# A change to a kernel

A Trainium2 kernel in Tile. Each change is traced through the code before it is run; then its result is given, and at the end why.

## The inputs

From the reference program:

~~~python
D_MODEL = 1024
BATCH = 1
SEQ = 512
DEPTH = 1
A_HEADS = 8
A_GROUPS = 2
A_HPG = A_HEADS // A_GROUPS
HEAD_DIM = 64
A_WIDTH = A_HEADS * HEAD_DIM
KV_WIDTH = A_GROUPS * HEAD_DIM
CMP_BLOCK = 32
CMP_STRIDE = 16
CMP_HIDDEN = 128
SLC_BLOCK = 64
SLC_TOP_N = 16
WINDOW = 512
Q_BLOCK = 128
ROPE_THETA = 10000.0
FORCE_SCORE = 1e30
B_HEADS = 4
B_KDIM = 128
B_VDIM = 128
B_FWIDTH = B_HEADS * B_KDIM
B_WIDTH = B_HEADS * B_VDIM
CHUNK = 64
NORM_EPS = 1e-5
IN_SPLITS = (A_WIDTH,
             6 * KV_WIDTH,
             A_HEADS * 3,
             A_WIDTH,
             B_FWIDTH,
             B_FWIDTH,
             B_WIDTH,
             B_WIDTH,
             D_MODEL,
             D_MODEL)
IN_WIDTH = sum(IN_SPLITS)
SPLIT_POINTS = tuple(int(v) for v in np.cumsum(IN_SPLITS)[:-1])
kernel_name = "nsa_hgrn2_gated_parallel_deepnorm"
_drawn_inputs = setup_inputs
def setup_inputs(seed: int = 0) -> dict:
    key = jax.random.key(seed)
    ks = jax.random.split(key, 20)
    beta = (8 * DEPTH) ** -0.25
    nrm = lambda k, shape, s: jax.random.normal(k, shape, jnp.float32) * s
    return {
        "x": nrm(ks[0], (BATCH, SEQ, D_MODEL), 1.0),
        "w_in": nrm(ks[1], (DEPTH, D_MODEL, IN_WIDTH), D_MODEL ** -0.5),
        "b_in": nrm(ks[2], (DEPTH, IN_WIDTH), 0.01),
        "pe_cmp_k": nrm(ks[3], (DEPTH, CMP_BLOCK, HEAD_DIM), 0.1),
        "w_cmp_k1": nrm(ks[4], (DEPTH, CMP_BLOCK * HEAD_DIM, CMP_HIDDEN), (CMP_BLOCK * HEAD_DIM) ** -0.5),
        "w_cmp_k2": nrm(ks[5], (DEPTH, CMP_HIDDEN, HEAD_DIM), CMP_HIDDEN ** -0.5),
        "pe_cmp_v": nrm(ks[6], (DEPTH, CMP_BLOCK, HEAD_DIM), 0.1),
        "w_cmp_v1": nrm(ks[7], (DEPTH, CMP_BLOCK * HEAD_DIM, CMP_HIDDEN), (CMP_BLOCK * HEAD_DIM) ** -0.5),
        "w_cmp_v2": nrm(ks[8], (DEPTH, CMP_HIDDEN, HEAD_DIM), CMP_HIDDEN ** -0.5),
        "hgrn_lb_logits": nrm(ks[9], (DEPTH + 1, B_FWIDTH), 0.1),
        "hgrn_norm_g": 1.0 + nrm(ks[10], (DEPTH, B_WIDTH), 0.01),
        "w_branch_a": nrm(ks[11], (DEPTH, A_WIDTH, D_MODEL), beta * A_WIDTH ** -0.5),
        "w_branch_b": nrm(ks[12], (DEPTH, B_WIDTH, D_MODEL), beta * B_WIDTH ** -0.5),
        "w_out": nrm(ks[13], (DEPTH, D_MODEL, D_MODEL), beta * D_MODEL ** -0.5),
        "ln_g": 1.0 + nrm(ks[14], (DEPTH, D_MODEL), 0.01),
        "ln_b": nrm(ks[15], (DEPTH, D_MODEL), 0.01),
    }
def setup_inputs(seed=0):
    import zlib
    import numpy as np
    out = dict(_drawn_inputs(seed))
    spreads = {}
    factors = {'b_in': 8.0,
     'pe_cmp_k': 8.0,
     'w_cmp_k1': 8.0,
     'w_cmp_k2': 8.0,
     'pe_cmp_v': 8.0,
     'w_cmp_v1': 5.123,
     'w_cmp_v2': 4.009,
     'hgrn_lb_logits': 8.0,
     'hgrn_norm_g': 8.0,
     'w_branch_a': 2.974,
     'ln_g': 5.75,
     'ln_b': 5.727}
    for name, (base, spread) in spreads.items():
        noise = np.random.default_rng([zlib.crc32(name.encode()), seed]).standard_normal(out[name].shape)
        drawn = base * np.exp(spread * noise) if base else spread * noise
        out[name] = __import__('jax').numpy.asarray(drawn.astype(out[name].dtype))
    for name, factor in factors.items():
        out[name] = (out[name] * factor).astype(out[name].dtype)
    return out
~~~

## The kernel

This version passes the check below. Parts that the changes do not touch are left out, as marked.

~~~python
from contextlib import ExitStack
import numpy as np
import concourse.bass as bass
import concourse.tile as tile
from concourse import mybir
from concourse._compat import with_exitstack
F32 = mybir.dt.float32
F32R = mybir.dt.float32r
I32 = mybir.dt.int32
AF = mybir.ActivationFunctionType
ALU = mybir.AluOpType
AX = mybir.AxisListType
S = 512
DM = 1024
P = 128
KT = DM // P
# ... lines 17 to 23 stand in the diff
    0, 512, 1280, 1304, 1816, 2328, 2840, 3352, 3864, 4888)
C_END = 5912
_COLS = {"kcmp": C_KV, "vcmp": C_KV + 128, "kslc": C_KV + 256, "v0": C_KV + 384,
         "kwin": C_KV + 512, "v1": C_KV + 640}
# ... lines 28 to 34 stand in the diff
NB = 4 + len(M_TILES)
NV, PV = 256 + 24, 320
BRANCH = [("b", 0), ("b", 2), ("b", 4), ("a", 0), ("a", 2), ("b", 6), ("a", 4), ("a", 6)]
def _columns(name):
# ... lines 39 to 42 left out
O_LB = NB
O_NG = O_LB + 8
O_PEK = O_NG + 4
O_PEV = O_PEK + 16
# ... lines 47 to 57 stand in the diff
        for run in list(self.runs):
            if run[1] <= self.now:
                wait = next(run[0], None)
                if wait is None:
                    self.runs.remove(run)
                else:
                    run[1] = self.now + wait
        for work in self.late:
# ... lines 66 to 71 stand in the diff
@with_exitstack
def layer_kernel(ctx: ExitStack, tc: tile.TileContext, xT, xn, w0, wi, wf, wv, small, brow, consts,
                 w1, w2, wbr, wout, lng, lnb, out):
    nc = tc.nc
    V, A, G = nc.vector, nc.scalar, nc.gpsimd
    class T:
        @staticmethod
        def matmul(*a, **k):
            return tc.keep_in_program_order(nc.tensor.matmul(*a, **k))
        @staticmethod
        def transpose(*a, **k):
            return tc.keep_in_program_order(nc.tensor.transpose(*a, **k))
    def dma(o, i):
# ... lines 85 to 92 stand in the diff
    pst = ctx.enter_context(tc.tile_pool(name="pst", bufs=2, space=bass.MemoryType.PSUM))
    pso = ctx.enter_context(tc.tile_pool(name="pso", bufs=2, space=bass.MemoryType.PSUM))
    def T2(n=512, dt=F32):
# ... lines 96 to 101 stand in the diff
        return pa.tile([P, 512], F32, name="pa", tag="pa")
    def PS():
        return pss.tile([P, 512], F32, name="pss", tag="pss")
    def PT():
        return pst.tile([P, 512], F32, name="pst", tag="pst")
    def PO():
        return pso.tile([P, 512], F32, name="pso", tag="pso")
    def dma_act(o, i):
        tc.keep_in_program_order(A.dma_start(o, i))
    def act_set(name):
        return tc.keep_in_program_order(A.preload_act_table_set(name)).ins
    def split2(src, dst_hi, dst_lo):
        A.copy(dst_hi, src)
        V.tensor_tensor(dst_lo, src, dst_hi.bitcast(F32), ALU.subtract)
    first = T2(), T2()
    halves = slice(0, 256), slice(256, 512)
    for n in halves:
        dma(first[0][:, n], xT[:, 0, n])
        dma_act(first[1][:, n], w0[0][:, n])
# ... lines 121 to 123 left out
    warm = PO()
    for _ in range(7):
        T.matmul(warm[:, 0:128], zero, zero, start=True, stop=True)
    sml = cst.tile([P, O_END], F32, name="sml")
    con = cst.tile([P, K_SM], F32, name="con")
    xh, xl = [], []
    fps = [PO(), PO(), PS(), PS()]
    for kt in range(KT):
        xr, wr = first if kt == 0 else (T2(), T2())
        if kt:
            dma(xr, xT[:, kt])
            dma(wr, w0[kt])
        if kt == 4:
            dma(sml, small)
        h, l, wh, wl = T2(dt=F32R), T2(dt=F32R), T2(dt=F32R), T2(dt=F32R)
        xh.append(h)
        xl.append(l)
        if kt == 0:
            for n in halves:
                A.copy(h[:, n], xr[:, n])
                tc.keep_in_program_order(V.tensor_copy(wh[:, n], wr[:, n]))
                tc.keep_in_program_order(V.tensor_tensor(l[:, n], xr[:, n], h[:, n].bitcast(F32), ALU.subtract))
                tc.keep_in_program_order(V.tensor_tensor(wl[:, n], wr[:, n], wh[:, n].bitcast(F32), ALU.subtract))
            for i, j in ((0, 0), (1, 0), (0, 1), (1, 1)):
                for a, b in ((wh, h), (wh, l), (wl, h)):
                    for m in (2 * j, 2 * j + 1):
                        T.matmul(fps[m][:, halves[i]], a[:, 128 * m:128 * m + 128], b[:, halves[i]],
                                 start=i == 0 and a is wh and b is h, stop=False)
# ... lines 152 to 161 left out
    raws, parts = {}, {}
    def load(i):
        if i < len(order) and i not in raws:
            raws[i] = strm.tile([P, 1024], F32, name="wraw", tag="wraw")
            dma(raws[i], wf[i] if i < len(M_TILES) else wbr[i - len(M_TILES)])
    def split(i):
        if i < len(order) and i not in parts:
            hi = strm.tile([P, 1024], F32R, name="whi", tag="whi")
            lo = strm.tile([P, 1024], F32R, name="wlo", tag="wlo")
            split2(raws[i], hi, lo)
            parts[i] = hi, lo
    for i in range(3):
        load(i)
    smask, cosT, sinT, amask = [T2() for _ in range(4)]
    dma(con, consts[:, 0:K_SM])
    for i, t in enumerate((smask, cosT, sinT, amask)):
        dma(t, consts[:, K_SM + 512 * i:K_SM + 512 * i + 512])
    ident = con[:, K_ID:K_ID + 128]
# ... lines 180 to 184 left out
    ones = cst.tile([P, 32], F32, name="ones")
    G.memset(ones, 1.0 / 128.0)
    hbias = cst.tile([P, NB], F32, name="hbias")
    epst = cst.tile([P, 1], F32, name="epst")
    G.memset(epst, EPS)
    V.tensor_scalar(hbias, sml[:, 0:NB], 0.5, None, ALU.mult)
    attn_sb = [T2() for _ in range(4)]
    for t in attn_sb:
        G.memset(t, 0.0)
    kcB = cst.tile([P, 32], F32, name="kcB")
    vv = cst.tile([P, 4, 2, 256], F32R, name="vv")
    asum = cst.tile([P, 4, 512], F32, name="asum")
    vcB = cst.tile([P, 128], F32, name="vcB")
    split(0)
    sig_f = []
    for m in range(4):
        s = T2()
        A.activation(s, fps[m], AF.Sigmoid, bias=bias(m))
        sig_f.append(s)
    split(1)
    weave = _Weave()
    def proj(name):
        i = M_INDEX[name]
        load(i + 3)
        split(i + 2)
        hi, lo = parts[i]
        ps = PA()
        for kt in range(KT):
            if kt % 2 == 0:
                weave.tick()
            c = slice(128 * kt, 128 * kt + 128)
# ... lines 216 to 274 stand in the diff
        ps = PA()
        for kt in range(KT):
            if kt % 2 == 0:
                weave.tick()
            T.matmul(ps, xh[kt][:, c], wis[kt][0], start=kt == 0, stop=False)
            T.matmul(ps, xh[kt][:, c], wis[kt][1], start=False, stop=False)
            T.matmul(ps, xl[kt][:, c], wis[kt][0], start=False, stop=kt == KT - 1)
        v = T2()
        tc.keep_in_program_order(V.tensor_tensor(v, ps, bri, ALU.add))
        vi.append(v)
    vtail = []
    def split_vtail():
        for k in range(2):
            raw, hi, lo = T2(NV), T2(NV, F32R), T2(NV, F32R)
            dma(raw, wv[k])
            split2(raw, hi, lo)
            vtail.append((hi, lo))
    def proj_v():
        i = M_INDEX["v0"]
        load(i + 3)
        split(i + 2)
        load(i + 4)
        for tt in range(4):
            c = slice(128 * tt, 128 * tt + 128)
            ps = PA()
            for kt in range(KT):
                if kt % 4 == 0:
                    weave.tick()
                if kt < 6:
                    n = slice(PV * (kt % 3), PV * (kt % 3) + NV)
                    hi, lo = (t[:, n] for t in parts[i + kt // 3])
                else:
                    hi, lo = vtail[kt - 6]
                T.matmul(ps[:, 0:NV], xh[kt][:, c], hi, start=kt == 0, stop=False)
                T.matmul(ps[:, 0:NV], xh[kt][:, c], lo, start=False, stop=False)
                T.matmul(ps[:, 0:NV], xl[kt][:, c], hi, start=False, stop=kt == KT - 1)
            v = T2(NV)
            tc.keep_in_program_order(V.tensor_tensor(v, ps[:, 0:NV], brv, ALU.add))
            vd = vv[:, tt].rearrange("p b (g c) -> p b g c", c=64)
            v4 = v[:, 0:256].rearrange("p (b g c) -> p b g c", b=2, c=64)
            split2(v4, vd[:, :, 0:4:3], vd[:, :, 1:3])
            G.tensor_copy(gat[:, tt], v[:, 256:NV])
            vts.append(vv[:, tt])
        gates()
        split(i + 3)
    def silu_tile(name):
        ps, m = proj(name)
        s, dst = T2(), T2()
        A.activation(s, ps, AF.Sigmoid, bias=bias(m))
# ... lines 324 to 326 left out
        ps, m = proj(name)
        r = T2()
        A.activation(r, ps, AF.Identity, bias=bias(m))
# ... lines 330 to 333 left out
        ps = PT()
# ... lines 335 to 354 left out
    def hgrn(h):
# ... lines 356 to 365 left out
        eb, e1, e2 = T2(), T2(), T2()
# ... lines 367 to 388 left out
        ps = transpose4(e2, 3)
# ... lines 390 to 394 left out
        at = attn_sb[h]
# ... lines 396 to 405 left out
        st = T2()
# ... lines 407 to 424 left out
    def hgrn_norm():
        while len(osq) < 4:
            yield 1
        yield D["n0"]
        pm = PS()
# ... lines 430 to 432 left out
        V.tensor_scalar(rs, pm, EPS, None, ALU.add)
        yield D["n1"]
# ... lines 435 to 438 left out
        exps.append(act_set("exp_and_others"))
        rms = []
        for h in range(4):
            rms.append(T2())
            for b in range(4):
                dma(rms[h][32 * b:32 * b + 32], rs[32 * h:32 * h + 32])
            yield 3
        yield D["n2"] - 9
        for h in range(4):
            while "zb%d" % h not in zs:
                yield 1
            o = osq[h][0]
            G.tensor_tensor(o, o, rms[h], ALU.mult)
# ... lines 452 to 454 left out
            split2(o, *ob[h])
            yield 1
    def cmp_hidden(a, de):
        tt = T2()
        for g in range(2):
            for r in range(2):
                dma(tt[64 * r:64 * r + 64, 256 * g:256 * g + 256],
# ... lines 462 to 464 left out
        for t in mvv:
            G.memset(t[:, :, :, 31], 0.0)
        yield D["c0"]
        pe = sml[:, (O_PEK, O_PEV)[a]:(O_PEK, O_PEV)[a] + 16]
        ttv = tt.rearrange("p (g n e) -> p g n e", g=2, e=8)
        for jh in range(2):
            V.tensor_tensor(mvv[jh][:, :, :, 0:31], ttv[:, :, jh:jh + 31].rearrange("p g n e -> p e g n"),
                            pe[:, 8 * jh:8 * jh + 8].unsqueeze(2).unsqueeze(3).to_broadcast([P, 8, 2, 31]),
                            ALU.add)
        mvs[a] = mv
    mvs, ready = [None, None], set()
    def cmp_kv():
# ... lines 477 to 482 stand in the diff
                T.matmul(hp[64 * a:64 * a + 64, 0:128], mvs[a][j // 8][:, 64 * (j % 8):64 * (j % 8) + 64],
                         w1s[a][j // 4][:, 128 * (j % 4):128 * (j % 4) + 128], start=j == 0, stop=j == 15)
            if j == 7:
                yield 1
        he, hs = T2(128), T2(128)
        A.activation(he, hp[:, 0:128], AF.Exp, scale=-1.0)
        V.tensor_scalar(he, he, 1.0, None, ALU.add)
# ... lines 490 to 495 stand in the diff
        V.tensor_copy(hT[:, 0:64], ps[:, 0:64])
# ... lines 497 to 502 stand in the diff
            T.matmul(ps[:, 64 + 64 * g:128 + 64 * g], hT[:, 64 + 128 * g:192 + 128 * g], w2s[:, 128:192],
                     start=False, stop=g == 1)
        for g in range(2):
            V.tensor_copy(kcB[64 * g:64 * g + 64], ps[64 * g:64 * g + 64, 32 * g:32 * g + 32])
        A.copy(vcB, ps[:, 64:192])
        ready.add("cmp")
    gat = cst.tile([P, 4, 24], F32, name="gat")
    gv = gat.rearrange("p i (h b) -> p i h b", b=3)
    def gates():
        gflat = gat.rearrange("p i c -> p (i c)")
        A.activation(gflat, gflat, AF.Exp, scale=-1.0)
        V.tensor_scalar(gflat, gflat, 1.0, 2.0, ALU.add, ALU.mult)
        V.reciprocal(gflat, gflat)
        V.tensor_tensor(gv[:, :, :, 0], gv[:, :, :, 0], rvalid.unsqueeze(2).to_broadcast([P, 4, 8]), ALU.mult)
        ready.add("gates")
    def rope(raw):
        rot, r = T2(), T2()
        for b in range(4):
            dma(rot[32 * b:32 * b + 32], raw[32 * (b ^ 1):32 * (b ^ 1) + 32])
        V.tensor_tensor(r, raw, cosT, ALU.mult)
        return r, rot
    KH = cst.tile([P, 2, 512], F32R, name="kh")
    KL = cst.tile([P, 2, 512], F32R, name="kl")
    def keys(br, raw):
        r, rot = rope(raw)
        yield D["r0"]
        V.tensor_tensor(rot, rot, sinT, ALU.mult)
        V.tensor_tensor(r, r, rot, ALU.add)
        split2(r, KH[:, br], KL[:, br])
        ready.add("keys%d" % br)
    QAB = {}
    def queries(m, q):
        r, rot = rope(q)
        yield D["r0"]
        V.tensor_tensor(rot, rot, sinT, ALU.mult)
        V.tensor_tensor(r, r, rot, ALU.add)
        QAB[m] = T2(dt=F32R), T2(dt=F32R)
# ... lines 540 to 547 stand in the diff
                gs = slice(64 * g, 64 * g + 64)
                T.matmul(pg[g][32 * m:32 * m + 32], kcB[gs], qraw[m][gs], start=True, stop=True)
        sT = T2(), T2()
        A.copy(sT[0], pg[0])
        V.tensor_copy(sT[1], pg[1])
        yield D["p2"]
# ... lines 554 to 559 stand in the diff
        V.tensor_tensor(s.rearrange("p (i m n) -> p i m n", i=4, n=32),
                        ps.rearrange("p (i m n) -> p i m n", i=4, n=32),
                        cmask.unsqueeze(2).to_broadcast([P, 4, 4, 32]), ALU.add)
        mx = SM(16, "mx")
        V.tensor_reduce(mx, s3, AX.X, ALU.max)
        V.tensor_tensor(s3, s3, mx.unsqueeze(2).to_broadcast([P, 16, 32]), ALU.subtract)
        A.activation(s, s, AF.Exp, scale=0.125)
        yield D["p0"]
        while "gates" not in ready:
            yield 1
        V.tensor_reduce(mx, s3, AX.X, ALU.add)
        V.reciprocal(mx, mx)
        mxm = mx.rearrange("p (i m) -> p i m", i=4)
# ... lines 573 to 649 stand in the diff
                rows = slice(32 * m, 32 * m + 32)
                T.matmul(pc[m][64 * g:64 * g + 64], vcB[rows, 64 * g:64 * g + 64], PTc[g][rows],
# ... lines 652 to 747 stand in the diff
                yield 1
            r = asum[:, m]
            V.tensor_tensor(r, r, zs["za%d" % m], ALU.mult)
            oa[m] = T2(dt=F32R), T2(dt=F32R)
            split2(r, *oa[m])
            yield 1
    oa = [None] * 4
    vi, vts, wis = [], [], []
    bri, brv = T2(), T2(NV)
    dma(bri, brow[:, 0:512].to_broadcast([P, 512]))
    dma(brv, brow[:, 512:512 + NV].to_broadcast([P, NV]))
    qs = []
    for m in range(4):
        his = T4()
        for kt in (2 * m, 2 * m + 1):
            raw, hi, lo = T2(), his[:, kt % 2], T2(dt=F32R)
            dma(raw, wi[kt])
            split2(raw, hi, lo)
# ... lines 766 to 772 stand in the diff
            dma(w1s[a][j], w1[a, :, 512 * j:512 * j + 512])
    nat = act_set("natural_log_exp_and_others")
    with tc.issue_after(nat):
        lower_bounds()
        for h in range(4):
            k, lf = T2(), T2()
            fg = sig_f[h]
            V.tensor_scalar(fg, fg, oml[:, h:h + 1], lb[:, h:h + 1], ALU.mult, ALU.add)
            V.tensor_scalar(k, fg, -1.0, 1.0, ALU.mult, ALU.add)
            A.activation(lf, fg, AF.Ln)
            klf[h] = k, lf
    exps.append(act_set("exp_and_others"))
    def cmp_tile(a, name):
        ps, m = proj(name)
# ... lines 787 to 789 left out
        weave.start(cmp_hidden(a, de))
    qraw = []
    def q_tile(m):
        qraw.append(evac("q%d" % m))
        weave.start(queries(m, qraw[m]))
    for t in range(4):
        weave.start(hgrn(t), D["h0"])
        proj_i(t)
    for name in SEQ:
        if name[1:] == "cmp":
            cmp_tile("kv".index(name[0]), name)
            if name[0] == "v":
                weave.start(cmp_kv())
            continue
        if name[0] == "k":
            weave.start(keys(int(name == "kwin"), evac(name)))
            continue
        if name[0] == "q":
            m = int(name[1])
            if m == 0:
                split_vtail()
            q_tile(m)
            if m == 1:
# ... lines 813 to 825 stand in the diff
            A.activation(t, ps, AF.Tanh, bias=hbias[:, m:m + 1], scale=0.5)
        V.scalar_tensor_tensor(z, t, 1.0, z, ALU.add, ALU.mult)
        zs[name] = z
    wo, woraw = [], {}
    def load_out(kt):
        if 0 <= kt < 8:
            woraw[kt] = [T2(), T2()]
            for hf in range(2):
                dma(woraw[kt][hf], wout[kt, :, 512 * hf:512 * hf + 512])
    def minus_mean(src, scale=1.0):
        s = SM(2, "rsum")
        for hf in range(2):
            A.activation(src[hf], src[hf], AF.Identity, scale=scale, accum_out=s[:, hf:hf + 1])
        nm = SM(1, "nm")
        V.tensor_scalar(nm, s[:, 0:1], s[:, 1:2], -1.0 / DM, ALU.add, ALU.mult)
        return nm
# ... lines 842 to 844 left out
    def split_out(kt):
        hl = [(T2(dt=F32R), T2(dt=F32R)) for _ in range(2)]
        nm = wmean[kt]
        for raw, (hi, lo) in zip(woraw[kt], hl):
            A.activation(hi, raw, AF.Identity, bias=nm)
            V.scalar_tensor_tensor(lo, raw, nm, hi.bitcast(F32), ALU.add, ALU.subtract)
        wo.append(hl)
# ... lines 852 to 855 left out
            split_out(n)
        if 0 <= n + 1 < 8:
            mean_out(n + 1)
    gm = {}
# ... lines 860 to 866 stand in the diff
            out_ahead(2 * i + "ab".index(c) - 16)
    y, rb = [], {}
    lg, lbn = [T2(), T2()], [T2(), T2()]
    for n, (mix, m0) in enumerate(BRANCH):
        i = len(M_TILES) + n
        load(i + 3)
        split(i + 2)
        hi, lo = parts[i]
        if mix == "a" and m0 == 0:
            weave.drain()
        for m in (m0, m0 + 1):
            ps = (PA, PS)[m % 2]()
            for kt in range(4):
                if kt % 2 == 0:
                    weave.tick()
                o4 = (oa if mix == "a" else ob)[kt]
                c = slice(512 * (m - m0) + 128 * kt, 512 * (m - m0) + 128 * kt + 128)
                T.matmul(ps, hi[:, c], o4[0], start=kt == 0, stop=False)
                T.matmul(ps, hi[:, c], o4[1], start=False, stop=False)
                T.matmul(ps, lo[:, c], o4[0], start=False, stop=kt == 3)
            r = T2()
            V.scalar_tensor_tensor(r, gm["g%s%d" % (mix, m)], 1.0, ps, ALU.add, ALU.mult)
            if mix == "b":
                rb[m] = r
            else:
                V.tensor_tensor(r, r, rb[m], ALU.add)
                hl = T2(dt=F32R), T2(dt=F32R)
                split2(r, *hl)
                y.append(hl)
        out_ahead(n)
    for hf in range(2):
        n = slice(512 * hf, 512 * hf + 512)
# ... lines 899 to 905 stand in the diff
        nm = minus_mean(res[tt], ALPHA)
        for hf in range(2):
            A.activation(res[tt][hf], res[tt][hf], AF.Identity, bias=nm)
    eye, r2h, r2l = T2(128, F32R), T2(256, F32R), T2(256, F32R)
    rlast = res[3][1][:, 256:512]
    V.tensor_copy(eye, ident)
    A.activation(r2h, rlast, AF.Identity, scale=2.0)
    V.scalar_tensor_tensor(r2l, rlast, 2.0, r2h.bitcast(F32), ALU.mult, ALU.subtract)
    def outputs(ps, tt, hf, a, b):
        c = slice(128 * tt, 128 * tt + 128)
        for kt in range(8):
            hi, lo = wo[kt][hf]
            T.matmul(ps, y[kt][0][:, c], hi[:, a:b], start=kt == 0, stop=False)
            T.matmul(ps, y[kt][0][:, c], lo[:, a:b], start=False, stop=False)
            T.matmul(ps, y[kt][1][:, c], hi[:, a:b], start=False, stop=kt == 7)
            yield kt
    for tt in range(3):
        bst = SM(12, "bst")
        xr = res[tt]
        bank = (PT, PO, PA)[tt]
        pso_ = bank(), bank()
        runs = [outputs(pso_[hf], tt, hf, 0, 512) for hf in range(2)]
        if tt == 0:
            for _ in zip(*runs):
                pass
        for hf in range(2):
            for _ in runs[hf]:
                pass
            V.scalar_tensor_tensor(xr[hf], pso_[hf], 0.5, xr[hf], ALU.mult, ALU.add)
            V.bn_stats(bst[:, 6 * hf:6 * hf + 6], xr[hf])
            V.tensor_tensor(xr[hf], xr[hf], lg[hf], ALU.mult)
        ag = SM(2, "ag")
        V.bn_aggr(ag, bst[:, 0:12])
        rs = SM(1, "rs")
        with tc.issue_after(nat):
            A.activation(rs, ag[:, 1:2], AF.Sqrt, bias=epst)
        V.reciprocal(rs, rs)
        for hf in range(2):
            V.scalar_tensor_tensor(xr[hf], xr[hf], rs[:, 0:1], lbn[hf], ALU.mult, ALU.add)
            dma(out[128 * tt:128 * tt + 128, 512 * hf:512 * hf + 512], xr[hf])
    xr, ss, junk = res[3], SM(4, "ss"), T2()
    for u, (hf, a, b) in enumerate(((0, 0, 512), (1, 0, 256))):
        ps = PS()[:, 0:b - a]
        for _ in outputs(ps, 3, hf, a, b):
            pass
        V.scalar_tensor_tensor(xr[hf][:, a:b], ps, 0.5, xr[hf][:, a:b], ALU.mult, ALU.add)
        A.activation(junk[:, 0:b - a], xr[hf][:, a:b], AF.Square, accum_out=ss[:, u:u + 1])
        V.tensor_tensor(xr[hf][:, a:b], xr[hf][:, a:b], lg[hf][:, a:b], ALU.mult)
    V.tensor_scalar(ss[:, 0:1], ss[:, 0:1], 1.0 / DM, EPS, ALU.mult, ALU.add)
    V.scalar_tensor_tensor(ss[:, 1:2], ss[:, 1:2], 1.0 / DM, ss[:, 0:1], ALU.mult, ALU.add)
    ps = PT()[:, 0:256]
    run = outputs(ps, 3, 1, 256, 512)
    next(run)
    T.matmul(ps, eye, r2h, start=False, stop=False)
    T.matmul(ps, eye, r2l, start=False, stop=False)
    for _ in run:
# ... lines 962 to 967 left out
    for hf, a, b, store in ((0, 0, 512, dma), (1, 0, 256, dma_act), (1, 256, 512, dma)):
# ... lines 969 to 988 left out
def kernel(**inputs):
    import concourse.bacc as _bacc
    from concourse.bass_utils import run_bass_kernel_spmd as _run
# ... lines 992 to 995 left out
    w0 = np.ascontiguousarray(w[:, C_F:C_F + 512].reshape(8, 128, 512))
    wi = np.ascontiguousarray(w[:, C_I:C_I + 512].reshape(8, 128, 512))
    wf = np.zeros((len(M_TILES), 128, 8, 128), f32)
# ... lines 999 to 1001 left out
    for m, name in enumerate(M_TILES):
        c = _columns(name)
        wf[m] = w[:, c].reshape(8, 128, 128).transpose(1, 0, 2)
# ... lines 1005 to 1007 left out
    for j in range(2):
        t = wf[M_INDEX["v%d" % j]].reshape(128, 1024)
# ... lines 1010 to 1018 left out
    w1 = np.stack([a[n][0].reshape(16, 128, 128).transpose(1, 0, 2).reshape(128, 2048)
                   for n in ("w_cmp_k1", "w_cmp_v1")])
    w2 = np.concatenate([a["w_cmp_k2"][0], a["w_cmp_k2"][0], a["w_cmp_v2"][0]], axis=1)
    wb = np.stack([a["w_branch_a"][0].reshape(2, 4, 64, 1024).transpose(1, 0, 2, 3).reshape(512, 1024),
                   a["w_branch_b"][0]]).reshape(2, 4, 128, 8, 128)
    wbr = np.stack([np.concatenate([wb["ab".index(c), :, :, m + j].transpose(1, 0, 2).reshape(128, 512)
                                    for j in range(2)], axis=1) for c, m in BRANCH])
    arrays_in = dict(
        xT=xT, xn=x, w0=w0, wi=wi,
# ... lines 1028 to 1034 stand in the diff
        arrays["in_%s_dram" % name] = v
        args.append(nc.dram_tensor("in_%s_dram" % name, v.shape, mybir.dt.from_np(v.dtype),
                                   kind="ExternalInput").ap())
    args.append(nc.dram_tensor("out_0_dram", (S, DM), F32, kind="ExternalOutput").ap())
    with tile.TileContext(nc) as tc:
# ... lines 1040 to 1042 left out
~~~

## The check

Each version is built for the chip and then run in the instruction-level simulator with its race detector on. The run must end, and the outputs must be finite and agree with the reference within bounds. A version can fail by a data race, a semaphore race, a deadlock, NaN or inf, wrong values, a read of memory that it has not written, or a refusal by the build. The simulator fills memory that was never written with NaN and refuses most reads of bytes that still belong to an earlier tile. Tile gives a tile its slot at its first write; tiles of one tag take their slots in the order in which the code first writes them, while other ready work may be reordered; a deadlock over slots is found when the kernel is built.

## Change 1, to the kernel above

~~~diff
--- before.py
+++ after.py
@@ -17,7 +17,6 @@
 NEG = -1.0e30
 ALPHA = 2.0 ** 0.25
 EPS = 1e-5
-ROWS, LAST = "ga1", "gb2"
 AHEAD = 1
 FIRST = 2.0 ** -64
 C_Q, C_KV, C_G, C_ZA, C_QB, C_F, C_I, C_ZB, C_GA, C_GB = (
@@ -28,7 +27,7 @@
 for _n, _c, _k in (("qb", C_QB, 4), ("q", C_Q, 4), ("zb", C_ZB, 4), ("za", C_ZA, 4),
                    ("ga", C_GA, 8), ("gb", C_GB, 8)):
     _COLS.update({"%s%d" % (_n, _i): _c + 128 * _i for _i in range(_k)})
-SEQ = "kcmp vcmp kslc kwin q0 q1 v zb0 q2 zb1 q3 zb2 zb3 za0 za1 za2 za3".split()
+SEQ = "kslc q0 kwin q1 v q2 q3 kcmp vcmp zb0 zb1 zb2 zb3 za0 za1 za2 za3".split()
 M_TILES = ("qb0 qb1 qb2 qb3 " + " ".join(SEQ).replace(" v ", " v0 v1 ") + " "
            "ga0 gb0 ga1 gb1 ga2 gb2 ga3 gb3 ga4 gb4 ga5 gb5 ga6 gb6 ga7 gb7").split()
 M_INDEX = {n: i for i, n in enumerate(M_TILES)}
@@ -47,11 +46,11 @@
 O_END = O_PEV + 16
 K_ID, K_TRI, K_CM, K_RV, K_SM, K_COS, K_SIN, K_MASK, K_END = (
     0, 128, 256, 384, 388, 900, 1412, 1924, 2436)
-D = dict(h0=8, h2=4, h3=6, h4=2, h5=8, h6=4, n0=3, n1=2, n2=9, c0=1, c1=6, c2=7, c3=7,
-         r0=5, p0=4, p1=9, p2=1, b0=2, a0=3, a1=0, a3=1, a4=1, a5=1, s0=15, s2=0, s3=1, a6=1, v0=2, v1=3, v2=2, v3=3, w0=2, w1=1, w2=2, w3=4, a7=2, a8=1)
+D = dict(h0=8, h2=4, h3=6, h4=2, h5=8, h6=4, n0=3, n1=2, n2=9, c0=1, c1=6, c2=7, c3=7, r0=5, p0=4, p1=9, p2=1,
+         s0=10, s2=0, s3=1, v0=10, v1=10, v2=9, v3=11, e0=4, e1=3, t0=2, t1=4, t2=3, t3=1, t4=2, a5=1)
 class _Weave:
     def __init__(self):
-        self.now, self.runs, self.late, self.edge = 0, [], [], 0
+        self.now, self.runs, self.late, self.held = 0, [], [], 0
     def start(self, chain, delay=0):
         self.runs.append([chain, self.now + delay])
     def tick(self):
@@ -66,6 +65,10 @@
             work()
         self.late.clear()
         self.now += 1
+    def claim(self, ticks):
+        while self.now < self.held:
+            yield 1
+        self.held = self.now + ticks
     def drain(self):
         while self.runs:
             self.tick()
@@ -85,8 +88,10 @@
         tc.keep_in_program_order(nc.sync.dma_start(o, i))
     cst = ctx.enter_context(tc.tile_pool(name="cst", bufs=1))
     strm = ctx.enter_context(tc.tile_pool(name="strm", bufs=3))
-    t2 = ctx.enter_context(tc.tile_pool(name="t2", bufs=63))
-    t4 = ctx.enter_context(tc.tile_pool(name="t4", bufs=4))
+    t2 = ctx.enter_context(tc.tile_pool(name="t2", bufs=57))
+    t4 = ctx.enter_context(tc.tile_pool(name="t4", bufs=3))
+    big = ctx.enter_context(tc.tile_pool(name="big", bufs=1))
+    turn = ctx.enter_context(tc.tile_pool(name="turn", bufs=1))
     sm = ctx.enter_context(tc.tile_pool(name="sm", bufs=8))
     pa = ctx.enter_context(tc.tile_pool(name="pa", bufs=2, space=bass.MemoryType.PSUM))
     pss = ctx.enter_context(tc.tile_pool(name="pss", bufs=2, space=bass.MemoryType.PSUM))
@@ -96,6 +101,8 @@
         return t2.tile([P, n], dt, name="t2", tag="t2")
     def T4():
         return t4.tile([P, 2, 512], F32R, name="t4", tag="t4")
+    def BIG():
+        return big.tile([P, 4096], F32, name="big", tag="big")
     def SM(n, name):
         return sm.tile([P, n], F32, name="sm_" + name, tag="sm")
     def PA():
@@ -216,59 +223,6 @@
             T.matmul(ps, hi[:, c], xh[kt], start=kt == 0, stop=False)
             T.matmul(ps, hi[:, c], xl[kt], start=False, stop=False)
             T.matmul(ps, lo[:, c], xh[kt], start=False, stop=kt == KT - 1)
-        return ps, 4 + i
-    LOWER, UPPER, FULL = slice(0, 64), slice(64, 128), slice(0, 128)
-    narrow, half = [False], {}
-    ORDER = mybir.DependencyInfo(mybir.DependencyClass.Sync, mybir.DependencyReason.DATA)
-    def hand_over(*last):
-        step = tc.keep_in_program_order(G.nop()).ins
-        for m in last:
-            tc.add_manual_dep(step, m.ins.name, ORDER, reason="last product in the rows before")
-        return step
-    def take(step, m):
-        tc.add_manual_dep(m.ins, step.name, ORDER, reason="one bank, other rows of the array")
-    def proj_any(name):
-        return (proj, proj_rows)[M_INDEX[ROWS] <= M_INDEX[name] <= M_INDEX[LAST]](name)
-    def product(ps, i, kt, x, r, start, stop):
-        w, b = parts[i][x == 2], (xh, xl)[x == 1]
-        return T.matmul(ps, w[r, 128 * kt:128 * kt + 128], b[kt][r], start=start, stop=stop)
-    def products3(ps, i, kt):
-        for x in range(3):
-            product(ps, i, kt, x, FULL, kt == 0 and x == 0, kt == KT - 1 and x == 2)
-    def proj_rows(name):
-        i = M_INDEX[name]
-        load(i + 3)
-        split(i + 2)
-        if i not in half:
-            half[i] = PA()
-            for kt in range(4):
-                if kt % 2 == 0:
-                    weave.tick()
-                products3(half[i], i, kt)
-            narrow[0] = True
-        ps = half.pop(i)
-        weave.edge = weave.now
-        if i == M_INDEX[LAST]:
-            narrow[0] = False
-            for kt in range(4, KT):
-                if kt % 2 == 0:
-                    weave.tick()
-                products3(ps, i, kt)
-            return ps, 4 + i
-        weave.tick()
-        nxt = half[i + 1] = PA()
-        for q in range(8):
-            if q == 4:
-                step = hand_over(one, two)
-            if q in (2, 4, 6):
-                weave.tick()
-            lo, up = (LOWER, UPPER) if q < 4 else (UPPER, LOWER)
-            for x in range(3):
-                one = product(ps, i, 4 + q % 4, x, lo, False, q == 7 and x == 2)
-                two = product(nxt, i + 1, q % 4, x, up, q == 0 and x == 0, False)
-                if q == 4 and x == 0:
-                    take(step, one)
-                    take(step, two)
         return ps, 4 + i
     def proj_i(tt):
         c = slice(128 * tt, 128 * tt + 128)
@@ -477,6 +431,7 @@
         yield D["c1"]
         while None in mvs:
             yield 1
+        yield from weave.claim(5)
         hp = PS()
         for j in range(16):
             for a in range(2):
@@ -490,6 +445,7 @@
         V.reciprocal(he, he)
         V.tensor_tensor(hs, hp[:, 0:128], he, ALU.mult)
         yield D["c2"]
+        yield from weave.claim(2)
         ps = PT()
         T.transpose(ps[:, 0:128], hs, ident)
         hT = T2()
@@ -497,6 +453,7 @@
         V.tensor_copy(hT[:, 64:320].rearrange("p (g r n) -> p g r n", g=2, r=4),
                       ps[:, 64:128].rearrange("p (g n) -> p g n", g=2).unsqueeze(2).to_broadcast([P, 2, 4, 32]))
         yield D["c3"]
+        yield from weave.claim(2)
         ps = PT()
         T.matmul(ps[:, 0:64], w2s[:, 0:128], hT[:, 0:64], start=True, stop=False)
         for g in range(2):
@@ -540,8 +497,9 @@
         split2(r, *QAB[m])
     PTc = {}
     def cmp_scores():
-        while "cmp" not in ready:
-            yield 1
+        while "cmp" not in ready or len(qraw) < 4:
+            yield 1
+        yield from weave.claim(2)
         pg = PS(), PS()
         for m in range(4):
             for g in range(2):
@@ -554,6 +512,7 @@
         for g in range(2):
             weave.start(cmp_probs(g, sT[g]), 2 * g)
     def cmp_probs(g, src):
+        yield from weave.claim(2)
         ps = transpose4(src)
         s = T2()
         s3 = s.rearrange("p (x n) -> p x n", n=32)
@@ -573,77 +532,114 @@
         V.tensor_tensor(mxm, mxm, gv[:, :, 4 * g:4 * g + 4, 0], ALU.mult)
         V.tensor_tensor(s3, s3, mx.unsqueeze(2).to_broadcast([P, 16, 32]), ALU.mult)
         yield D["p1"]
+        yield from weave.claim(2)
         ps = transpose4(s)
         PTc[g] = T2()
         A.copy(PTc[g], ps)
     units = [(i, brs) for i in range(3, -1, -1) for brs in (((0,), (1,)) if i >= 2 else ((0, 1),))]
-    probs, pv_at = {}, [0]
-    slot, alone = [-1, 0], [False]
-    def visit(i):
-        if weave.now != slot[0]:
-            if narrow[0]:
-                if (weave.now - weave.edge) % D["w%d" % i]:
-                    return False
-            elif weave.now < slot[1]:
-                return False
-        slot[:] = weave.now, weave.now + D["v%d" % i]
-        return True
+    turned, finished, accs = [0], [0], {}
+    blocks = []
     def attn_scores():
-        while not {"keys0", "keys1", "gates"} <= ready or len(QAB) < 4:
-            yield 1
+        blocks.append(BIG())
         for u, (i, brs) in enumerate(units):
             n, nb = 128 * (i + 1), len(brs)
-            mn, den, ts = SM(8 * nb, "mn"), SM(8 * nb, "dn"), ([], [])
-            for ms in ((0, 1), (2, 3)) if u == 0 else ((0,), (1,), (2,), (3,)):
-                while u - pv_at[0] > 1 + (ms[0] == 0) or not visit(i):
+            for ms in ((0, 1, 2, 3),) if i == 0 else ((0, 1), (2, 3)):
+                while not {"keys%d" % b for b in brs} <= ready or not set(ms) <= set(QAB):
                     yield 1
-                dsts, alone[0] = {}, u > 0
+                yield from weave.claim(D["e0"])
+                nm = len(ms)
+                mn, den, ts = SM(2 * nm * nb, "mn"), SM(2 * nm * nb, "dn"), {}
+                dsts = {}
                 for z, m in enumerate(ms):
-                    if i or z == 0:
-                        pg = (PS(), PS()) if z == 0 else (PT(), PT())
+                    if i or z % 2 == 0:
+                        pg = (PS(), PS()) if z < nm // 2 else (PT(), PT())
                     qh, ql = (t[:, 128 * i:128 * i + 128] for t in QAB[m])
                     for s, (q, k) in enumerate(((qh, KH), (qh, KL), (ql, KH))):
                         for ab in range(2):
                             r = slice(64 * ab, 64 * ab + 64)
-                            d = dsts[m, ab] = pg[ab][:, 256 * z * (i == 0):][:, 0:nb * n]
+                            d = dsts[m, ab] = pg[ab][:, 256 * (z % 2) * (i == 0):][:, 0:nb * n]
                             if nb == 1:
                                 kk = k[r, brs[0], 0:n]
                             else:
                                 d, kk = d.rearrange("p (b k) -> p b k", b=2), k[r, :, 0:n]
                             T.matmul(d, q[r], kk, start=s == 0, stop=s == 2)
                 def masked(ms=ms, dsts=dsts, mn=mn, den=den, ts=ts, n=n, nb=nb):
-                    for m in ms:
+                    for z, m in enumerate(ms):
                         for ab in range(2):
-                            p = T2()
+                            p = ts[m, ab] = T2()
                             for x in range(nb):
-                                c, h = slice(n * x, n * x + n), 4 * nb * ab + nb * m + x
+                                c, h = slice(n * x, n * x + n), (ab * len(ms) + z) * nb + x
                                 V.tensor_tensor_reduce(out=p[:, c], in0=dsts[m, ab][:, c], in1=amask[:, 512 - n:512],
                                                        op0=ALU.add, op1=ALU.min, scale=-0.125, scalar=3.0e38,
                                                        accum_out=mn[:, h:h + 1])
                                 A.activation(p[:, c], p[:, c], AF.Exp, bias=mn[:, h:h + 1], scale=-1.0,
                                              accum_out=den[:, h:h + 1])
-                            ts[ab].append(p)
                 weave.late.append(masked)
-                yield D["a6"] * len(ms)
-            yield D["a0"]
-            V.reciprocal(den, den)
-            den3 = den.rearrange("p (h b) -> p h b", b=nb)
-            V.tensor_tensor(den3, den3, gv[:, i, :, 1 + brs[0]:1 + brs[0] + nb], ALU.mult)
+                weave.start(soften(u, ms, ts, den), D["e1"])
+                yield D["v%d" % i]
+    def soften(u, ms, ts, den):
+        i, brs = units[u]
+        n, nb, nm = 128 * (i + 1), len(brs), len(ms)
+        while "gates" not in ready:
+            yield 1
+        V.reciprocal(den, den)
+        den4 = den.rearrange("p (g m b) -> p g m b", g=2, m=nm)
+        gate = gv[:, i, :, 1 + brs[0]:1 + brs[0] + nb].rearrange("p (g m) b -> p g m b", g=2)
+        V.tensor_tensor(den4, den4, gate[:, :, ms[0]:ms[0] + nm], ALU.mult)
+        for ab in range(2):
+            for z, m in enumerate(ms):
+                for x in range(nb):
+                    c, h = slice(n * x, n * x + n), (ab * nm + z) * nb + x
+                    if z % 2:
+                        A.mul(ts[m, ab][:, c], ts[m, ab][:, c], den[:, h:h + 1])
+                    else:
+                        V.tensor_scalar(ts[m, ab][:, c], ts[m, ab][:, c], den[:, h:h + 1], None, ALU.mult)
+        yield D["t0"]
+        while turned[0] < u:
+            yield 1
+        nst = nb * (i + 1)
+        view = blocks[0].rearrange("p (c h s) -> p c h s", h=8, s=32)
+        for ab in range(2):
+            for m in ms:
+                V.transpose(view[:, 0:4 * nst, 4 * ab + m], ts[m, ab][:, 0:128 * nst].rearrange("p (c s) -> p c s", s=32))
+        if ms[-1] == 3:
+            yield D["t3"]
+            w = turn.tile([P, 4096], F32R, name="turn", tag="turn")
+            to = w.bitcast(F32)[:, 0:1024 * nst].rearrange("p (c a x) -> p c a x", a=4, x=256)
+            of = blocks[0][:, 0:1024 * nst].rearrange("p (c b x) -> p c b x", b=4, x=256)
+            for a in range(4):
+                for b in range(4):
+                    dma(to[32 * b:32 * b + 32, :, a], of[32 * a:32 * a + 32, :, b])
+            turned[0] = u + 1
+            yield D["t1"]
+            for st in range(nst):
+                weave.start(values(u, st, w[:, 1024 * st:1024 * st + 1024]), D["t4"] * st)
+    def values(u, st, wf):
+        i, brs = units[u]
+        br, j = brs[st // (i + 1)], st % (i + 1)
+        hi = T4().rearrange("p b n -> p (b n)")
+        split2(wf.bitcast(F32), hi, wf)
+        yield D["t2"]
+        if (br, j) == (0, 0):
+            accs[i] = PO(), PO()
+        for ab in range(2):
+            for k, t in enumerate((hi, wf)):
+                T.matmul(accs[i][ab], vts[j][:, br, 128 * ab:128 * ab + 128],
+                         t.rearrange("p (a g x) -> p a g x", a=4, g=2)[:, :, ab],
+                         start=(br, j) == (0, 0) and k == 0, stop=(br, j) == (1, i) and k == 1)
+        if (br, j) == (1, i):
+            acc, o = accs[i], T2()
             for ab in range(2):
-                for m in range(4):
-                    for x in range(nb):
-                        c, k = slice(n * x, n * x + n), slice(4 * nb * ab + nb * m + x, 4 * nb * ab + nb * m + x + 1)
-                        if m % 2:
-                            A.mul(ts[ab][m][:, c], ts[ab][m][:, c], den[:, k])
-                        else:
-                            V.tensor_scalar(ts[ab][m][:, c], ts[ab][m][:, c], den[:, k], None, ALU.mult)
-                probs[u, ab] = ts[ab]
-    def attn_values():
+                own, other = slice(64 * ab, 64 * ab + 64), slice(64 - 64 * ab, 128 - 64 * ab)
+                A.copy(o[own], acc[ab][other])
+                V.tensor_tensor(o[own], o[own], acc[ab][own], ALU.add)
+            dst = asum[:, :, 128 * i:128 * i + 128].rearrange("p m (a s) -> p a m s", a=4)
+            V.tensor_tensor(dst, dst, o.rearrange("p (a m s) -> p a m s", a=4, m=4), ALU.add)
+            finished[0] += 1
+    def attn_sum():
         while len(PTc) < 2:
             yield 1
-        for _ in range(6):
-            if weave.now != slot[0] or not alone[0]:
-                yield 1
+        yield from weave.claim(3)
         pc = [PO(), PO(), PT(), PT()]
         for g in range(2):
             for m in range(4):
@@ -652,96 +648,8 @@
                          start=True, stop=True)
         for m in (2, 3, 0, 1):
             (A.copy, V.tensor_copy)[m % 2](asum[:, m], pc[m])
-        yield 1
-        accs, prev, owed, flip = {}, [], [], [0]
-        def operands(it, ab, k, r):
-            i, br, j, pts = it
-            return accs[i][ab], vts[j][r, br, 128 * ab:128 * ab + 128], pts[k][r, ab]
-        def bank(it):
-            if it[1:3] == (0, 0):
-                accs[it[0]] = PO(), PO()
-            return it[1:3] == (0, 0), it[1:3] == (1, it[0])
-        def whole(it):
-            begin, end = bank(it)
-            for ab in range(2):
-                for k in range(2):
-                    T.matmul(*operands(it, ab, k, FULL), start=begin and k == 0, stop=end and k == 1)
-            finish(it)
-        def row_half(it, q, step=None):
-            begin, end = (bank(it)[0], False) if step is None else (False, it[1:3] == (1, it[0]))
-            for k in range(2):
-                ms = []
-                for ab in range(2):
-                    ms.append(T.matmul(*operands(it, ab, k, UPPER if q ^ ab else LOWER), start=begin and k == 0,
-                                       stop=end and k == 1))
-                    if step and k == 0:
-                        take(step, ms[-1])
-            return ms
-        def first(it):
-            owed.append((it, 1 - flip[0], hand_over(*row_half(it, flip[0]))))
-            flip[0] ^= 1
-        def second():
-            row_half(*owed[0])
-            finish(owed.pop()[0])
-        def finish(it):
-            i, br, j, pts = it
-            if (br, j) == (1, i):
-                acc, o = accs[i], T2()
-                for ab in range(2):
-                    own, other = slice(64 * ab, 64 * ab + 64), slice(64 - 64 * ab, 128 - 64 * ab)
-                    A.copy(o[own], acc[ab][other])
-                    V.tensor_tensor(o[own], o[own], acc[ab][own], ALU.add)
-                dst = asum[:, :, 128 * i:128 * i + 128]
-                V.tensor_tensor(dst, dst, o.rearrange("p (m q) -> p m q", m=4), ALU.add)
-        for u, (i, brs) in enumerate(units):
-            n = 128 * (i + 1)
-            while (u, 1) not in probs or len(vts) < 4:
-                yield 1
-            yield D["a1"]
-            steps = [(x, j) for x in range(len(brs)) for j in range(i + 1)]
-            for at in (steps,) if i == 0 and not narrow[0] else [[s] for s in steps]:
-                while not visit(i):
-                    yield 1
-                done = []
-                for x, j in at:
-                    k = slice(n * x + 128 * j, n * x + 128 * j + 128)
-                    pq = (PS(), PS()) if done else (PT(), PT())
-                    for ab in range(2):
-                        for m in range(4):
-                            o = 256 * ab + 64 * m
-                            for h in range(2):
-                                r = slice(64 * h, 64 * h + 64)
-                                T.transpose(pq[h][:, o:o + 64], probs[u, ab][m][r, k], ident[r, r])
-                    done.append((x, j, pq))
-                if at[-1] == steps[-1]:
-                    pv_at[0] = u + 1
-                if owed:
-                    second()
-                while prev and not narrow[0]:
-                    whole(prev.pop(0))
-                for x, j, pq in done:
-                    pts = T4(), T4()
-                    for h in range(2):
-                        split2(pq[h].rearrange("p (z q) -> p z q", q=64),
-                               *(t.rearrange("p b (m h q) -> p (b m) h q", m=4, h=2)[:, :, h] for t in pts))
-                    prev.append((i, brs[x], j, pts))
-                    if narrow[0]:
-                        yield D["a7"]
-                        if owed:
-                            second()
-                        if len(prev) > 1 and narrow[0]:
-                            first(prev.pop(0))
-                    else:
-                        yield D["a3"]
-                        if len(at) > 1 and x == 0:
-                            whole(prev.pop(0))
-            if not narrow[0]:
-                yield D["a4"]
-                while owed or prev:
-                    second() if owed else whole(prev.pop(0))
-        while owed or prev:
-            yield 1
-            second() if owed else whole(prev.pop(0))
+        while finished[0] < 4:
+            yield 1
         yield D["a5"]
         for m in range(4):
             while "za%d" % m not in zs:
@@ -766,7 +674,8 @@
             wis.append((hi, lo))
         qs.append(silu_tile("qb%d" % m))
     w2s = T2(192)
-    w1s = [[T2() for _ in range(4)] for _ in range(2)]
+    w1b = BIG()
+    w1s = [[w1b[:, 2048 * a + 512 * j:2048 * a + 512 * j + 512] for j in range(4)] for a in range(2)]
     dma(w2s, w2)
     for a in range(2):
         for j in range(4):
@@ -813,13 +722,13 @@
                 weave.start(hgrn_norm(), D["s2"])
             if m == 3:
                 weave.start(cmp_scores(), D["s3"])
-                weave.start(attn_scores(), D["s0"])
-                weave.start(attn_values())
+                weave.start(attn_sum())
             continue
         if name == "v":
+            weave.start(attn_scores(), D["s0"])
             proj_v()
             continue
-        ps, m = proj_any(name)
+        ps, m = proj(name)
         z, t = T2(), T2()
         A.activation(z, ps, AF.Identity, bias=bias(m))
         with tc.issue_after(exps[-1]):
@@ -860,7 +769,7 @@
     for i in range(8):
         for c in "ab":
             name = "g%s%d" % (c, i)
-            ps, m = proj_any(name)
+            ps, m = proj(name)
             gm[name] = T2()
             with tc.issue_after(exps[-1]):
                 A.activation(gm[name], ps, AF.Tanh, bias=hbias[:, m:m + 1], scale=0.5)
@@ -899,7 +808,8 @@
         dma(lg[hf], lng[:, n].to_broadcast([P, 512]))
         dma(lbn[hf], lnb[:, n].to_broadcast([P, 512]))
     nat = act_set("sqrt_and_others")
-    res = [[T2(), T2()] for _ in range(4)]
+    resb = BIG()
+    res = [[resb[:, 1024 * tt + 512 * hf:1024 * tt + 512 * hf + 512] for hf in range(2)] for tt in range(4)]
     for tt in range(4):
         for hf in range(2):
             dma(res[tt][hf], xn[128 * tt:128 * tt + 128, 512 * hf:512 * hf + 512])
@@ -1028,7 +938,7 @@
         wf=wf.reshape(len(M_TILES), 128, 1024), wv=wv[6:], small=small, brow=brow, consts=_constants(),
         w1=w1, w2=w2, wbr=wbr, wout=a["w_out"][0].reshape(8, 128, 1024),
         lng=a["ln_g"][0:1], lnb=a["ln_b"][0:1])
-    nc = _bacc.Bacc("TRN2", target_bir_lowering=False, num_devices=1)
+    nc = _bacc.Bacc("TRN2", target_bir_lowering=False, num_devices=1, dynamic_dma_scratch_size=1024)
     arrays, args = {}, []
     for name, v in arrays_in.items():
         v = np.ascontiguousarray(v)
~~~

### Trace

1. Hunks in order.
 - `ROWS, LAST` go. `SEQ` is reordered, with `kcmp vcmp` after `q3`. `D` gets new delays.
 - `_Weave` gets `held` and `claim`; `edge` goes.
 - Pools: `t2` 63 to 57 slots, `t4` 4 to 3, new `big` (1) and `turn` (1). A `BIG` helper is added.
 - Row-half projection helpers, `hand_over`, `take` and `proj_rows` go.
 - `cmp_kv`, `cmp_scores` and `cmp_probs` get `claim` calls.
 - Attention is rewritten: `attn_scores`, `soften`, `values`, `attn_sum`. Probabilities are transposed by `V.transpose` in 32x32 blocks into BIG, then moved by DMA into `turn`.
 - `w1s` and `res` become slices of BIG tiles.
 - `proj_any` becomes `proj`; `attn_scores` starts at `v`.
 - `Bacc` gets `dynamic_dma_scratch_size=1024`.

2. Removed names. Do any readers of `proj_any`, `narrow`, `half`, `FULL`, `slot` or `probs` remain? Both callers of `proj_any` now say `proj(name)`, and the other readers were inside the removed bodies. The manual dependencies went together with the split-row products they ordered. In the printed lines nothing still uses the old names.

3. SBUF space, in bytes per partition.
 - NB is 42, because `M_TILES` has 38 entries, so `sml` is 86 floats, 344 (352 padded).
 - `con` 1552 (1568), `ones` 128, `hbias` 168 (192), `epst` 32, `kcB` 128, `vv` 8192, `asum` 8192, `vcB` 512, `gat` 384, `KH` and `KL` 8192: about 27870.
 - `strm`: three tags x 3 x 4096 = 36864. `t2`: 57 x 2048 = 116736. `t4`: 3 x 4096 = 12288. `big` and `turn`: 32768. `sm`: 8 x 64 = 512.
 - The sum is about 227040. The Trainium skill's SBUF page gives 224 KiB active, 229376, less a DMA scratch. With a scratch of 1024 the limit is about 228,200, leaving about 1,150 for constants in left-out lines.
 - The old version had about 2,200 left under a 16 KiB scratch. It is tight, but the printed lines show no overflow; left-out constants decide the rest.

4. Scratch use. Does any DMA need the software rings? `dma` issues on `nc.sync` and `dma_act` on `A`. The DMA page says that rings in SBUF belong to the GpSimd path only. No printed DMA is issued from GpSimd.

5. BIG, one slot, three tenants: `w1b`, the attention block, `resb`. Is the order of use free of a cycle? Count ticks from the start of `v` as 0.
 - `proj_v` takes ticks 0-7, `q2` 8-11, `q3` 12-15, `kcmp` 16-19, `vcmp` 20-23, `zb0` 24-27, `zb1` 28-31.
 - `attn_scores` runs at tick 10, for unit 0 and ms (0,1). `soften` runs at 13 and its `V.transpose` calls at 15. They must wait for `w1b`.
 - The pair (2,3) waits for `QAB[3]`, written at tick 21, so it runs at 22. Its `soften` runs at 25, transposes at 27, and the turn DMAs at 28.
 - `cmp_kv` starts at 24, yields 6, and reads `w1s` at ticks 30 and 31.
 - The turn DMAs therefore stand ahead of those reads in program order, on the ordered sync queue. The reads need `mvs`, whose DMAs are emitted at ticks 20 and 24, before 28. The `zb1` weights were loaded three projections earlier. The `values` products come at tick 35, after the reads on TensorE.
 - No cycle shows here: `w1b` can be released before anything on TensorE waits for the transposes.

6. The `t4` pool, now three slots. Who holds T4 tiles? The unchanged setup loop runs `for m in range(4):` with `his = T4()`, then `raw, hi, lo = T2(), his[:, kt % 2], T2(dt=F32R)`, `split2(raw, hi, lo)` and `wis.append((hi, lo))`.
 - Trip m=0 writes tile 0, the hi parts of kt 0 and 1. Trip m=1 writes tile 1, for kt 2 and 3. Trip m=2 writes tile 2, for kt 4 and 5. Trip m=3 wants a fourth tile, for kt 6 and 7.
 - All three slots are occupied at that point. When is tile 0 released? Its readers are in `proj_i`, such as `T.matmul(ps, xh[kt][:, c], wis[kt][0], start=kt == 0, stop=False)`, over `range(KT)`, called for t = 0..3. The last reader of tile 0 is in `proj_i(3)` at kt=1.

7. Can that release happen before tile 3 is written? `T.matmul` wraps every product in `tc.keep_in_program_order`. Within `proj_i(0)`, kt=6 reads `wis[6][0]`, which is tile 3. The readers of tiles 0-2 in `proj_i(1)` to `proj_i(3)` stand behind it on TensorE.
 - Tile 3's first write, `A.copy(dst_hi, src)` in `split2`, waits for a slot.
 - The slot waits for `proj_i(3)`, kt 1 (tile 0), kt 3 (tile 1) or kt 5 (tile 2).
 - Each waits in order for `proj_i(0)`, kt 6.
 - That product waits for tile 3's data.
 The cycle closes and no reordering of ScalarE or VectorE work breaks it. With four slots, as before, tile 3 took the fourth one.

8. Could something shrink the demand? `T4` still returns `[P, 2, 512]` under tag `t4`, one slot per tile, and `wis` is emptied nowhere in printed code. The `his = T4()` line is in no hunk, so it stays. `w1s` and `res` moved to BIG, but `wis` did not. The demand of four simultaneous tiles stands against `bufs=3`.

9. Remaining places. In `values`, `hi` is a T4 tile read only by its own four products, so three slots would rotate there.
 - `V.transpose` takes SBUF input and output in 32x32 blocks, and the DVE page describes that form.
 - `accum_out` columns: `(ab * nm + z) * nb + x` reaches 15 for nm=4, nb=2, inside the 16 columns of `SM(2 * nm * nb)`.
 - Turn DMAs: for nst=4, `1024 * nst` is 4096, within both tiles.
 - These places give no earlier failure.

10. Weighing. The `t4` cycle arises in setup, before any attention, and holds on every schedule because TensorE products keep program order. The space total is the only rival; it is close, but the printed lines fit. The forecast is that the build finds a slot deadlock at the fourth `his` tile.

Verdict before the run: it deadlocks (chance of passing: 4 in 100).

### Result

The version deadlocked.

~~~text
DeadlockException: Deadlock detected!
Tile t4_513 (needed by I-517, InstTensorCopy from kernel.py::121) is waiting for a slot of tag 't4' (without tag= or offset=, a tile's tag is its name) of pool 't4' (bufs=3); all of that tag's slots are held by t4_375, t4_421, t4_467.
If the tiles on a line above must be live at the same time, raise bufs= for their tag or give some of them another tag.
  line 949, in kernel: with tile.TileContext(nc) as tc:
~~~

## Trying a fix

Steps 6 and 7 found it: t4_513 is the fourth `his`; t4_375, t4_421 and t4_467 hold `bufs=3`. A repair needs eight early halves without more SBUF; idle `turn` holds exactly 4096 columns. Separately, `values` adds into `asum` at tick 65, before `attn_sum` writes it at 75.

~~~diff
--- before.py
+++ after.py
@@ -635,4 +635,6 @@
                 V.tensor_tensor(o[own], o[own], acc[ab][own], ALU.add)
             dst = asum[:, :, 128 * i:128 * i + 128].rearrange("p m (a s) -> p a m s", a=4)
+            while "sum" not in ready:
+                yield 1
             V.tensor_tensor(dst, dst, o.rearrange("p (a m s) -> p a m s", a=4, m=4), ALU.add)
             finished[0] += 1
@@ -649,4 +651,5 @@
         for m in (2, 3, 0, 1):
             (A.copy, V.tensor_copy)[m % 2](asum[:, m], pc[m])
+        ready.add("sum")
         while finished[0] < 4:
             yield 1
@@ -666,8 +669,8 @@
     dma(brv, brow[:, 512:512 + NV].to_broadcast([P, NV]))
     qs = []
+    wih = turn.tile([P, 4096], F32R, name="turn", tag="turn")
     for m in range(4):
-        his = T4()
         for kt in (2 * m, 2 * m + 1):
-            raw, hi, lo = T2(), his[:, kt % 2], T2(dt=F32R)
+            raw, hi, lo = T2(), wih[:, 512 * kt:512 * kt + 512], T2(dt=F32R)
             dma(raw, wi[kt])
             split2(raw, hi, lo)
~~~

The eight `hi` parts live in one `turn` tile, released after `proj_i(3)`, before the first attention move needs that slot; `t4` then serves only `values`, and no space is added. The guard holds each addition until the copies into `asum` stand in the program; both `PO` slots are already read out by then. Remaining risks: the 57 `t2` slots, whose left-out users cannot be counted, and the last `turn` tile, which waits for products emitted after its moves. Chance of passing: 62 in 100.

The patched version passed the check.

The pass confirms that the fault is cured, for the check and not run on a chip: the setup parts sit in one `turn` tile, and four slots of `t4` are no longer wanted. The wait on `"sum"` orders an addition behind the copies that would overwrite it. The tick count asks for it, but no run tested it alone. The ticks 65 and 75, and the statement that `t4` serves only `values`, are read from the printed lines; left-out lines could not be checked for them. The patch keeps the change and gives up only early additions.

## Why change 1 failed

The deciding rule comes from the message: tiles of one tag that must live at the same time need as many slots. Before the change, `bufs=4` gave each `his` its own. The order that `keep_in_program_order` fixes on TensorE leaves no schedule in which a holder is released first.

On a chip. The build stops while the instructions are being ordered, so no program exists and nothing reaches a chip.

The trace in hindsight. The cause was reached. Steps 6 to 8 decided it. Step 6 leaves out one reader of the `his` tiles, the subtraction in `split2`; it comes before the products, so the last reader that the step names holds.

Step 5 is false in one number: "The `values` products come at tick 35". The turn DMAs are at 28 and `t1=4` gives 32. A chain started inside `tick` misses that pass over `list(self.runs)`, so it first runs at 33, and `t2=3` gives 36.

Step 9 is false where it says `hi` is "read only by its own four products": the four products of `values` read `hi` twice (k = 0) and `wf` twice, and the subtraction in `split2` reads `hi` as well. It also passes over the order of `asum`: `values` adds into it with no wait for the plain copies in `attn_sum`. So step 10 misses a rival where it calls the space total "the only rival": by the tick count, the addition at 65 stands before the first write of `asum` in the printed lines.

The byte sum in step 3 recounts to 227040, with about 1,150 left under about 228,200, but it leaves out the constants of left-out lines. The deadlock did not settle the single BIG slot of step 5. The pass of the patched version, with the same pools, shows that the space suffices and that the BIG slot closes no cycle there.

To carry over. When a pool's `bufs` is lowered for a new use of its tag, count the tiles of that tag that unchanged code elsewhere keeps live together, and check whether the reader that frees a slot stands behind one that needs the next tile.
